# A change to a kernel

A Trainium2 kernel in Tile. Each change is traced through the code before it is run; then its result is given, and at the end why.

## The reference

~~~python
import jax
import jax.numpy as jnp
from jax import lax
import numpy as np
D_MODEL = 1024
BATCH = 1
SEQ = 512
DEPTH = 2
CHUNK = 64
N_META = 16
N_HEADS_A = 8
HEAD_DIM = 64
D_A = N_HEADS_A * HEAD_DIM
N_IDX_HEADS = 8
IDX_DIM = HEAD_DIM
TOPK_MAX = 256
POOL_WINDOWS = (2, 4, 8, 16)
N_POOL_GROUPS = len(POOL_WINDOWS)
D_B = D_MODEL // 2
POOL_GROUP_DIM = D_B // N_POOL_GROUPS
Q_BLOCK = 128
ROPE_THETA = 10000.0
EPS = 1e-6
NEG_INF = -1e30
IN_WIDTHS = (D_A, HEAD_DIM, HEAD_DIM, D_A, D_B, D_B, N_IDX_HEADS * IDX_DIM, IDX_DIM, N_IDX_HEADS, 2 * D_MODEL)
D_IN = sum(IN_WIDTHS)
kernel_name = 'hybrid_dsa_pool_gated_block'
def rms_norm(x, g):
    xf = x.astype(jnp.float32)
    y = xf * lax.rsqrt(jnp.mean(xf * xf, axis=-1, keepdims=True) + EPS)
    return (y * g.astype(jnp.float32)).astype(x.dtype)
def rope_tables(length, dim):
    inv_freq = 1.0 / (ROPE_THETA ** (jnp.arange(0, dim, 2, dtype=jnp.float32) / dim))
    ang = jnp.arange(length, dtype=jnp.float32)[:, None] * inv_freq[None, :]
    ang = jnp.concatenate([ang, ang], axis=-1)
    return jnp.cos(ang), jnp.sin(ang)
def apply_rope(x, cos, sin):
    half = x.shape[-1] // 2
    xf = x.astype(jnp.float32)
    rot = jnp.concatenate([-xf[..., half:], xf[..., :half]], axis=-1)
    return (xf * cos + rot * sin).astype(x.dtype)
def chunk_id(pos):
    return jnp.where(pos < N_META, 0, 1 + (pos - N_META) // CHUNK)
def indexer_sparse_attention(q, k, v, q_idx, k_idx, w_idx, k_top):
    B, T = q.shape[0], q.shape[1]
    n_blk = -(-T // Q_BLOCK)
    t_pad = n_blk * Q_BLOCK
    def to_blocks(a):
        a = jnp.pad(a, [(0, 0), (0, t_pad - T)] + [(0, 0)] * (a.ndim - 2))
        return jnp.moveaxis(a.reshape((B, n_blk, Q_BLOCK) + a.shape[2:]), 1, 0)
    key_chunk = chunk_id(jnp.arange(T))
    query_chunk = chunk_id(jnp.arange(t_pad)).reshape(n_blk, Q_BLOCK)
    k_idx_f = k_idx.astype(jnp.float32)
    idx_scale = (N_IDX_HEADS ** -0.5) * (IDX_DIM ** -0.5)
    attn_scale = HEAD_DIM ** -0.5
    gather = jax.vmap(lambda table, ids: table[ids])
    def one_block(args):
        qb, qib, wib, qcb = args
        s = jnp.einsum('bqhd,bkd->bqhk', qib.astype(jnp.float32), k_idx_f)
        score = jnp.einsum('bqhk,bqh->bqk', jax.nn.relu(s), wib.astype(jnp.float32) * idx_scale)
        visible = key_chunk[None, :] <= qcb[:, None]
        score = jnp.where(visible[None], score, NEG_INF)
        _, sel = lax.top_k(score, k_top)
        valid = key_chunk[sel] <= qcb[None, :, None]
        kg = gather(k, sel)
        vg = gather(v, sel)
        logits = jnp.einsum('bqhd,bqkd->bqhk', qb, kg).astype(jnp.float32) * attn_scale
        logits = jnp.where(valid[:, :, None, :], logits, NEG_INF)
        p = jax.nn.softmax(logits, axis=-1).astype(vg.dtype)
        return jnp.einsum('bqhk,bqkd->bqhd', p, vg)
    out = lax.map(one_block, (to_blocks(q), to_blocks(q_idx), to_blocks(w_idx), query_chunk))
    return jnp.moveaxis(out, 0, 1).reshape(B, t_pad, N_HEADS_A, HEAD_DIM)[:, :T]
def multiscale_pool(u, pool_w, pool_b, pool_s):
    B, T, C = u.shape
    G = POOL_GROUP_DIM
    uf = u.astype(jnp.float32)
    cs = jnp.concatenate([jnp.zeros((B, 1, C), jnp.float32), jnp.cumsum(uf, axis=1)], axis=1)
    t1 = jnp.arange(1, T + 1, dtype=jnp.float32)
    means = []
    for g, w in enumerate(POOL_WINDOWS):
        csg = cs[..., g * G:(g + 1) * G]
        lag = jnp.concatenate([jnp.zeros((B, w, G), jnp.float32), csg[:, :T + 1 - w]], axis=1)
        cnt = jnp.minimum(t1, float(w))
        means.append((csg[:, 1:] - lag[:, 1:]) / cnt[None, :, None])
    pooled = (jnp.concatenate(means, axis=-1) - uf).astype(u.dtype).reshape(B, T, N_POOL_GROUPS, G)
    mixed = jnp.einsum('btgc,gcd->btgd', pooled, pool_w) + pool_b.reshape(N_POOL_GROUPS, G)
    return mixed.reshape(B, T, C) * pool_s
def hybrid_layer(x, norm_g, w_in, qn_g, kn_g, pool_w, pool_b, pool_s, w_a, w_b, w_out, cos, sin, k_top):
    B, T, _ = x.shape
    h = rms_norm(x, norm_g)
    proj = jnp.einsum('btd,de->bte', h, w_in)
    q, k, v, gate_a, u_b, gate_b, q_idx, k_idx, w_idx, merge = jnp.split(
        proj, np.cumsum(IN_WIDTHS)[:-1].tolist(), axis=-1)
    cos_h, sin_h = cos[:, None, :], sin[:, None, :]
    q = apply_rope(rms_norm(q.reshape(B, T, N_HEADS_A, HEAD_DIM), qn_g), cos_h, sin_h)
    k = apply_rope(rms_norm(k, kn_g), cos, sin)
    q_idx = apply_rope(q_idx.reshape(B, T, N_IDX_HEADS, IDX_DIM), cos_h, sin_h)
    k_idx = apply_rope(k_idx, cos, sin)
    attn = indexer_sparse_attention(q, k, v, q_idx, k_idx, w_idx, k_top).reshape(B, T, D_A)
    y_a = jnp.einsum('bte,ed->btd', attn * jax.nn.silu(gate_a), w_a)
    pooled = multiscale_pool(u_b, pool_w, pool_b, pool_s)
    y_b = jnp.einsum('bte,ed->btd', pooled * jax.nn.silu(gate_b), w_b)
    g_a, g_b = jnp.split(jax.nn.sigmoid(merge), 2, axis=-1)
    return x + jnp.einsum('btd,de->bte', g_a * y_a + g_b * y_b, w_out)
def setup_inputs(seed: int = 0) -> dict:
    key = jax.random.key(seed)
    ks = jax.random.split(key, 12)
    def nrm(k, shape, scale):
        return scale * jax.random.normal(k, shape, jnp.float32)
    return {
        'x': nrm(ks[0], (BATCH, SEQ, D_MODEL), 1.0),
        'meta_tokens': nrm(ks[1], (N_META, D_MODEL), 1.0),
        'norm_gain': 1.0 + nrm(ks[2], (DEPTH, D_MODEL), 0.05),
        'w_in': nrm(ks[3], (DEPTH, D_MODEL, D_IN), D_MODEL ** -0.5),
        'q_norm_gain': 1.0 + nrm(ks[4], (DEPTH, HEAD_DIM), 0.05),
        'k_norm_gain': 1.0 + nrm(ks[5], (DEPTH, HEAD_DIM), 0.05),
        'pool_w': nrm(ks[6], (DEPTH, N_POOL_GROUPS, POOL_GROUP_DIM, POOL_GROUP_DIM), POOL_GROUP_DIM ** -0.5),
        'pool_b': nrm(ks[7], (DEPTH, D_B), 0.02),
        'pool_scale': 1.0 + nrm(ks[8], (DEPTH, D_B), 0.1),
        'w_branch_a': nrm(ks[9], (DEPTH, D_A, D_MODEL), D_A ** -0.5),
        'w_branch_b': nrm(ks[10], (DEPTH, D_B, D_MODEL), D_B ** -0.5),
        'w_out': nrm(ks[11], (DEPTH, D_MODEL, D_MODEL), D_MODEL ** -0.5),
    }
def reference(x, meta_tokens, norm_gain, w_in, q_norm_gain, k_norm_gain, pool_w, pool_b, pool_scale,
              w_branch_a, w_branch_b, w_out):
    B, S, _ = x.shape
    k_top = min(TOPK_MAX, S // 4)
    meta = jnp.broadcast_to(meta_tokens.astype(x.dtype)[None], (B, N_META, D_MODEL))
    h = jnp.concatenate([meta, x], axis=1)
    T = S + N_META
    cos, sin = rope_tables(T, HEAD_DIM)
    for l in range(DEPTH):
        h = hybrid_layer(h, norm_gain[l], w_in[l], q_norm_gain[l], k_norm_gain[l], pool_w[l], pool_b[l],
                         pool_scale[l], w_branch_a[l], w_branch_b[l], w_out[l], cos, sin, k_top)
    return h[:, N_META:]
_drawn_inputs = setup_inputs
def setup_inputs(seed=0):
    import zlib
    import numpy as np
    out = dict(_drawn_inputs(seed))
    spreads = {}
    factors = {'q_norm_gain': 8.0, 'k_norm_gain': 8.0, 'pool_b': 6.016}
    for name, (base, spread) in spreads.items():
        noise = np.random.default_rng([zlib.crc32(name.encode()), seed]).standard_normal(out[name].shape)
        drawn = base * np.exp(spread * noise) if base else spread * noise
        out[name] = jnp.asarray(drawn.astype(out[name].dtype))
    for name, factor in factors.items():
        out[name] = (out[name] * factor).astype(out[name].dtype)
    return out
~~~

## The kernel

This version passes the check below. Parts that the changes do not touch are left out, as marked.

~~~python
from collections import deque
from contextlib import ExitStack, nullcontext
import concourse.bass as bass
import concourse.tile as tile
from concourse import mybir
from concourse._compat import with_exitstack
F32 = mybir.dt.float32
F32R = mybir.dt.float32r
AF = mybir.ActivationFunctionType
OP = mybir.AluOpType
AX = mybir.AxisListType
D = 1024
KT = D // 128
T = 528
# ... lines 15 to 22 left out
HB = 272
NCOL = 968
LB = 6
# ... lines 26 to 38 left out
LEAD = 5
# ... lines 40 to 42 left out
class Metered:
    def __init__(self, engine, cost):
        self.engine, self.cost, self.us = engine, cost, 0.0
    def __getattr__(self, name):
        fn = getattr(self.engine, name)
        def call(*a, **k):
            self.us += self.cost(name, *a)
            return fn(*a, **k)
        return call
def cols(ap):
# ... lines 53 to 56 left out
def pe_cost(name, out, a, b):
    if name == "transpose":
        return 0.082 if a.dtype == F32R else 0.107
    n = cols(b)
# ... lines 61 to 63 left out
def dve_cost(name, out, a=None, *rest):
    if name == "memset":
        return 0.1
    n = max(cols(out), cols(a))
    return 0.15 + n * (0.00052 if name in ("tensor_copy", "tensor_scalar") else 0.00104)
@with_exitstack
def tile_block(ctx: ExitStack, tc: tile.TileContext, x, meta, w_in, pool_w, w_a, w_b, w_out, rows, hgain, c_tab, out):
    nc = tc.nc
    act, gp = nc.scalar, nc.gpsimd
    pe, dve = Metered(nc.tensor, pe_cost), Metered(nc.vector, dve_cost)
    one = ctx.enter_context(tc.tile_pool(name="one", bufs=1))
    wpool = ctx.enter_context(tc.tile_pool(name="wpool", bufs=2))
    tmp = ctx.enter_context(tc.tile_pool(name="tmp", bufs=2))
    psum = ctx.enter_context(tc.tile_pool(name="psum", bufs=4, space=bass.MemoryType.PSUM))
    ctx.enter_context(tc.manual_schedule(engines={mybir.EngineType.PE, mybir.EngineType.DVE}))
    def f(ap):
        return ap.bitcast(F32)
# ... lines 81 to 83 left out
    def w_rows(w, c0, cols):
        return w.rearrange("(k p) e -> p k e", p=128)[:, :, c0:c0 + cols]
    chunks = []
    mixed, by_dma = set(), set()
    for l in range(2):
        wi = w_rows(w_in[l], 0, w_in.shape[2])
        chunks.append([(wi[:, :, 512:640], 0), (wi[:, :, 2688:2816], 128)])
# ... lines 91 to 97 left out
        chunks += [[(w_rows(w_a[l], c, 512), 0)] for c in (0, 512)]
        chunks += [[(w_rows(w_out[l], c, 256), 0)] for c in (0, 256, 512, 768)]
    W = {"load": 0, "prep": 0, "use": 0}
    raws, ready = {}, {}
    def w_load():
        c = W["load"]
        if c >= len(chunks):
            return
        W["load"] += 1
        kt = chunks[c][0][0].shape[1]
# ... lines 108 to 114 stand in the diff
    prep_q = deque()
    hold = [10 ** 6]
    popped = [0]
    progress = {}
    def prep_one():
        popped[0] += 1
        prep_q.popleft()()
    def w_tile():
        return wpool.tile([128, 1024], F32R, tag="w", name="w", bufs=8)
    def w_prep_enqueue(eng=dve):
        c = W["prep"]
        if c >= len(chunks):
            return
        W["prep"] += 1
        kt = chunks[c][0][0].shape[1]
        cols = 2048 // kt
        ready[c] = {}
        if c in mixed:
            prep_q.extend(mixed_prep(c))
            return
        parts = ready[c] = ([], [])
        def split(which):
            t = w_tile().rearrange("p (k e) -> p k e", e=cols)
            parts[which].extend(t[:, k] for k in range(kt // 2))
            return t
        his = {}
        def high(s):
            his[s] = split(0)
            act.copy(his[s], raws[c][s])
        def low(s):
            eng.tensor_sub(split(1), raws[c][s], f(his[s]))
            if s == 1:
                del raws[c]
                w_load()
        def second():
            low(0)
            high(1)
        def minus(s):
            t = split(1)
            act.activation(t, raws[c][s], AF.Copy, scale=-1.0)
            gp.dma_start(t, raws[c][s], accum_op=OP.add)
        def plus(s):
            t = split(0)
            act.copy(t, raws[c][s])
            if s == 1:
                del raws[c]
                w_load()
        if c in by_dma:
            prep_q.extend((lambda: minus(0), lambda: minus(1), lambda: plus(0), lambda: plus(1)))
        else:
            prep_q.extend((lambda: high(0), second, lambda: low(1)))
# ... lines 166 to 172 stand in the diff
            ops[n] = t
# ... lines 174 to 207 stand in the diff
            def item():
# ... lines 209 to 217 stand in the diff
    def chunk(ahead=True):
        flush_prep()
        c = W["use"]
        W["use"] += 1
        if ahead:
            w_prep_enqueue()
        return ready.pop(c)
    pend = deque()
    fill = deque()
    count = [0]
    rate = [1]
    def later(fn, n=2):
        pend.append((count[0] + n, fn))
    def pump(n=1):
        for _ in range(n):
            while fill:
# ... lines 234 to 236 left out
                except StopIteration:
                    fill.popleft()
    credit = [0.0]
    sel = deque()
# ... lines 241 to 246 left out
    def group_done():
# ... lines 248 to 253 left out
        if prep_q and hold[0]:
            hold[0] -= 1
# ... lines 256 to 260 left out
        while spare[0] > 0 and sel:
# ... lines 262 to 264 left out
            except StopIteration:
                sel.popleft()
            spare[0] -= dve.us - before
        seen[1] = dve.us
    def flush():
        while pend:
            pend.popleft()[1]()
    def drain():
        while fill:
# ... lines 274 to 277 left out
    act.activation(warm, ones, AF.Exp)
    idle = tmp.tile([128, 544], F32R, tag="L", name="idle", bufs=LB)
    gp.memset(f(idle), 0.0)
    gp.tensor_copy(idle[:, :512], f(idle[:, :512]))
    def spin(n):
        ps = bank("d")
        for _ in range(n):
            pe.matmul(ps[:, :512], idle[:, :128], idle[:, :512], start=True, stop=True)
    spin(W0)
    consts = one.tile([128, NCOL], F32, name="consts")
# ... lines 288 to 294 stand in the diff
    dma(par, rows)
    dma(xt[:, 0, :], x[0, 0:128, :])
    dma(xt[:, 1, :], x[0, 128:256, :])
    w_load()
    for t in range(2, 4):
        dma(xt[:, t, :], x[0, t * 128:(t + 1) * 128, :])
    dma(consts[:, 128:], c_tab[:, 128:])
    dma(gains, bass.AP(tensor=hgain.tensor, offset=hgain.offset, ap=[[0, 128], [128, 2], [64, 2], [1, 64]]))
    w_load()
    ident = consts[:, 0:128]
# ... lines 305 to 310 left out
    act.copy(identr, ident)
    mhalf = one.tile([128, 1], F32, name="mhalf")
    dve.memset(mhalf, -0.5)
    parT = one.tile([128, 32], F32, name="parT")
    psc = one.tile([128, 8], F32, name="psc")
    RES = [one.tile([128, KT, T], F32, tag="R", name="res")]
    dram = ctx.enter_context(tc.tile_pool(name="dram", bufs=1, space=bass.MemoryType.DRAM))
    KK = one.tile([128, 2, T], F32R, name="KK")
# ... lines 319 to 328 left out
    def small(n, name):
        return tmp.tile([128, n], F32, tag=f"sm{n}", name=name, bufs=6)
    def sheet(n, name):
        if n > HB:
            return tmp.tile([128, 544], F32, tag="L", name=name, bufs=LB)
        return tmp.tile([128, HB], F32, tag="tt", name=name, bufs=6)
    def tables(l):
        gk = tmp.tile([128, 64], F32, tag="gk", name="gk", bufs=1)
        gp.tensor_scalar(gk, gains[:, 1, l], -0.125, None, op0=OP.mult)
        gq = gains[:, 0, l]
        def bc(g):
            return g[:, None, :].to_broadcast([128, 5, 64])
        def sw(g):
            return g.rearrange("p (a d) -> p a d", a=2)[:, None, ::-1, :].to_broadcast([128, 5, 2, 32])
        s4 = stab.rearrange("p t (a d) -> p t a d", a=2)
        for tab, g, w in ((Ck, gk, Sk), (Cq, gq, Sq)):
            gp.tensor_tensor(tab, ctab, bc(g), op=OP.mult)
            gp.tensor_tensor(w.rearrange("p t (a d) -> p t a d", a=2), s4, sw(g), op=OP.mult)
    def inv_rms(o, i, eng=gp):
        half = mhalf[:o.shape[0], :1].to_broadcast(list(o.shape))
        if i is not None:
            eng.tensor_scalar(o, i, EPS, None, op0=OP.add)
        gp.tensor_tensor(o, o, half, op=OP.pow)
# ... lines 352 to 374 stand in the diff
        ps = bank("d")
        for h in H:
            for k in range(KT):
                pe.matmul(ps[:m, :e], h[:, k, s:s + m], w[0][k][:, :e], start=k == 0 and h is hhi, stop=False)
                if h is hlo and k == 3:
                    half_done()
        for k in range(KT):
            pe.matmul(ps[:m, :e], hhi[:, k, s:s + m], w[1][k][:, :e], start=False, stop=k == KT - 1)
        return ps
    def tok_trio(w, mid):
        hi, lo = H
        pss = [bank("v"), bank("d"), bank("d")]
        first, last_ = range(KT // 2), range(KT // 2, KT)
        for a, b, ks in ((hi, w[0], first), (lo, w[0], first), (hi, w[0], last_), (lo, w[0], last_),
                         (hi, w[1], range(KT))):
            if a is hi and ks is last_:
                mid()
            for k in ks:
                for t in range(3):
                    s, m = TOK[t]
                    pe.matmul(pss[t][:m, :KV], a[:, k, s:s + m], b[k][:, :KV], start=a is hi and b is w[0] and k == 0,
                              stop=b is w[1] and k == KT - 1)
        return pss
    def dense(w, mt_, a, n, rhs=H, kt=KT, late=False):
        ps = bank("d")
        c = slice(mt_ * 128, (mt_ + 1) * 128)
        steps = [(w[0], r, k) for k in range(kt) for r in rhs] + [(w[1], rhs[0], k) for k in range(kt)]
        if late:
            steps.sort(key=lambda e: e[1] is rhs[1])
        parts = max(n * kt // 1024, 1)
# ... lines 405 to 411 left out
    def kv_post(l, t, ps):
        s, m = TOK[t]
        p2 = ps[:m, :256].rearrange("p (g c) -> p g c", g=2)[:, :, 0:64]
        sq = tmp.tile([128, 64], F32, tag="tt", name="sq", bufs=6)
        ss = small(1, "ss")
        act.activation(sq[:m], ps[:m, 0:64], AF.Square, scale=HD ** -0.5, accum_out=ss[:m])
        rk = small(1, "rk")
        inv_rms(rk[:m], ss[:m])
        t1 = tmp.tile([128, HB], F32, tag="tt", name="t1", bufs=6)
        t2 = tmp.tile([128, HB], F32, tag="tt", name="t2", bufs=6)
        v1 = t1[:m, :128].rearrange("p (g d) -> p g d", g=2)
# ... lines 423 to 427 left out
        if t:
            act.activation(V[:, t - 1, :], ps[:, 64:128], AF.Copy, scale=0.5)
            act.activation(wab[:, t - 1], ps[:, 192:200], AF.Abs, scale=IDX_SCALE)
            act.activation(wsg[:, t - 1], ps[:, 192:200], AF.Sign, scale=-1.0 if t == 1 else 1.0)
        else:
            act.activation(VM, ps[:m, 64:128], AF.Copy, scale=0.5)
# ... lines 434 to 438 left out
            later(meta_values, 3)
        gp.tensor_tensor(t1[:m, :128], t1[:m, :128], t2[:m, :128], op=OP.add)
        ks = tmp.tile([128, 4, 128], F32R, tag="P", name="ks", bufs=3)
        k4 = ks[:m].rearrange("p (g a) (b d) -> p g a b d", g=2, b=2)
        b1 = v1[:, :, None, :].to_broadcast([m, 2, 2, 64])
# ... lines 444 to 458 left out
    def q_post(t, ps, normed, dst):
        s, m = TOK[t]
        p3 = ps[:m, :256].rearrange("p (h d) -> p h d", h=4)
        t1 = tmp.tile([128, HB], F32, tag="tt", name="t1", bufs=6)
        t2 = tmp.tile([128, HB], F32, tag="tt", name="t2", bufs=6)
        v1 = t1[:m, :256].rearrange("p (h d) -> p h d", h=4)
        C, S = (Cq[:m, t], Sq[:m, t]) if normed else (ctab[:m, t], stab[:m, t])
# ... lines 466 to 477 left out
            qs = tmp.tile([128, 544], F32R, tag="L", name="qs", bufs=LB)[:, :512].rearrange("p (h c) -> p h c", h=4)
# ... lines 479 to 495 left out
    def index_steps(i, g, qS):
        n = NK[i]
        for hh in range(4):
            h = 4 * g + hh
            r = tmp.tile([128, 544], F32, tag="L", name="r", bufs=LB)
            for o, w in KPARTS[i]:
# ... lines 502 to 505 left out
                act.activation(r[:, n - 1::-1] if i == 0 else r[:, o:o + e], ps[:, :e], AF.Relu,
                               scale=wab[:, i, h:h + 1])
# ... lines 508 to 539 left out
    QS = {}
    SIL = {}
    split_q = []
    def attention(ensure):
# ... lines 544 to 558 left out
        def soft(u):
# ... lines 560 to 562 left out
            L = {}
            for hh, pi, o, w, ps in st[u]:
                if pi == 0:
                    L[hh] = tmp.tile([128, 544], F32, tag="L", name="lt", bufs=LB)
# ... lines 567 to 574 left out
        def scale(u):
            i, j = divmod(u, 4)
            n = NK[i]
            L, sm = st[u]
# ... lines 579 to 584 left out
        def turn(u):
            i = u // 4
            L = st[u]
# ... lines 588 to 599 left out
        def values(u):
# ... lines 601 to 603 left out
            for bs, pt in st.pop(u):
# ... lines 605 to 608 left out
        def meta_turn(i):
            tp = bank("a")
            pe.transpose(tp[:, :128], pms[i].rearrange("p h c -> p (h c)"), ident)
            pt = tmp.tile([128, 128], F32, tag="ptm", name="ptm", bufs=1)
            act.copy(pt, tp[:, :128])
# ... lines 614 to 618 left out
        def gated(i):
            s = TOK[i + 1][0]
            dst = SIL["a"][:, :, s:s + 128]
            dve.tensor_tensor(dst, pvs[i].rearrange("p (a c) -> p a c", a=4), dst, op=OP.mult)
            split_q.append((s, 128))
        for u in range(-1, 17):
            if u + 1 < 16:
                logits(u + 1)
            if 0 <= u < 16:
                scale(u)
# ... lines 629 to 643 left out
    def meta_attn(qm):
# ... lines 645 to 650 left out
        lt = tmp.tile([128, 544], F32, tag="L", name="lt", bufs=LB)
        dve.tensor_reduce(mn, ps[:, :16], axis=AX.X, op=OP.min)
        act.activation(lt[:, :16], ps[:, :16], AF.Exp, scale=-1.0, bias=mn, accum_out=sm)
# ... lines 654 to 659 left out
        pe.transpose(tp[:16, :128], lt[:, :16], ident)
        pt = tmp.tile([128, 4, 2, 16], F32, tag="P", name="pt", bufs=3)
        act.copy(pt[:16], tp[:16, :128].rearrange("p (a b c) -> p a b c", a=4, b=2))
        yield
        pv = bank("v")
        for p in range(2):
            pe.matmul(pv[64 * p:64 * p + 64, :64], VM, pt[:16, :, p, :], start=True, stop=True)
        yield
        dst = SIL["a"][:, :, 0:16]
# ... lines 669 to 728 stand in the diff
            ops = ready[c]
            w_prep_enqueue()
            bs = [bank("d") for _ in range(3)]
            U, S, X = (bs[r] for r in ROLES[q % 3])
            done = [0]
            def product(ps, name, start):
                while progress[c] <= NEEDS[name]:
                    prep_one()
                B, wt = operands[name], ops[name]
                for k in range(4):
                    for e, (x, y) in enumerate(((0, 0), (0, 1), (1, 0))):
                        pe.matmul(ps[:, :n2], wt[:, x, k], B(y, k), start=start and k == e == 0,
                                  stop=k == 3 and e == 2, skip_group_check=True)
# ... lines 742 to 748 stand in the diff
                cs = slice(s0 + t * n2, s0 + (t + 1) * n2)
                if q < 4:
                    th = src if in_sheet else sheet(n2, "th")[:, :n2]
                    act.activation(th, src, AF.Tanh, scale=0.5)
# ... lines 753 to 759 stand in the diff
                gate(eh, t, o, True)
            def out(ps, name):
                o = sheet(n2, name)[:, :n2]
                act.copy(o, ps[:, :n2])
# ... lines 764 to 770 stand in the diff
            product(X, "a12", True)
            end()
            product(U, "s2", False)
            u = out(U, "u2")
            total(0, 0, X, p1)
            end()
            product(S, "s1", True)
            p5 = out(S, "p5")
            end()
            product(U, "s3", False)
            total(1, 1, U, p5)
            end()
            product(S, "s4", False)
            if q == 7:
                alos()
            end()
            product(U, "a22", False)
            total(0, 1, S, u)
            gate(1, 0, U[:, :n2], False)
# ... lines 790 to 799 stand in the diff
        for t in ts_:
            s, m = TOK[t]
            src = mt if t == 0 else xt[:, t - 1, :]
            with tc.issue_after(after) if after else nullcontext():
                act.activation(junk[:m], src, AF.Square, scale=D ** -0.5, accum_out=ss0[:m, t:t + 1])
        for c in (slice(0, 2), slice(2, 3)) if hf == 0 else (slice(3, 5),):
            inv_rms(rstd[:, c], ss0[:, c])
        for t in ts_:
            s, m = TOK[t]
            src = mt if t == 0 else xt[:, t - 1, :]
            kk = KT if t == 0 else 4
            for k0 in range(0, KT, kk):
                tp = bank("v" if t == 0 else "a")
                for k in range(kk):
                    c = (k0 + k) * 128
                    pe.transpose(tp[:, k * m:(k + 1) * m], src[:, c:c + 128], ident[:m, :m])
                (act.copy if (t, k0) == (2, 0) else dve.tensor_copy)(
                    RES[0][:, k0:k0 + kk, s:s + m], tp[:, :kk * m].rearrange("p (k c) -> p k c", k=kk))
    tp = bank("d")
    pe.transpose(tp[:, :32], par, ident[:32, :32])
    dve.tensor_copy(parT, tp[:, :32])
    dve.tensor_scalar(psc, parT[:, 24:32], 0.5, None, op0=OP.mult)
    x_half(0)
    w_prep_enqueue(gp)
    flush_prep()
    halved = norm_half(0, 0, rstd, LAG0, ())
    def second_x():
        x_half(1, halved)
        tables(0)
    hooks = {0: second_x, 1: lambda: norm_half(0, 1, rstd, LAG1)}
    for l in range(2):
        full = [(0, 0, HB, 0), (1, HB, T - HB, 0)]
        halves = full if l == 0 else [(1, 16, T - 16, 0)]
        wk = chunk()
# ... lines 834 to 840 stand in the diff
        pss = tok_trio(wk, hooks[0])
        flush_prep()
        w = chunk(ahead=False)
        for t in range(3):
            later(lambda t=t, ps=pss[t]: kv_post(l, t, ps), 1)
        group_done()
        hooks[1]()
        for what, t in (("q", 1), ("q", 2), ("k", 3), ("k", 4), ("q", 3), ("q", 4)):
            if what == "k":
                ps = tok_group(t, wk, KV)
                later(lambda t=t, ps=ps: kv_post(l, t, ps), 1)
            else:
                index_queries(t, 0, w)
            group_done()
# ... lines 855 to 863 stand in the diff
            w = chunk()
            for t in range(0 if l == 0 else 1, 5):
# ... lines 866 to 878 stand in the diff
            for mi in range(2):
                j = 2 * c + mi
                for hf, a, n, o in halves:
                    ps = dense(w, mi, a, n)
                    th = sheet(n, "th")
                    act.activation(th[:, :n], ps[:, :n], AF.Tanh, scale=0.5)
# ... lines 885 to 891 stand in the diff
        def finish(j, u, cur):
            dve.scalar_tensor_tensor(cur[:, 16:544], cur[:, 16:544], 1.0 / (2 << j), u[:, 16:544], op0=OP.mult,
                                     op1=OP.subtract)
        def mix(j, u, pj, l=l, pw=pw, sb=sb, mhi=mhi, mlo=mlo, halves=halves):
            b = parT[:, 16 + 4 * l + j:17 + 4 * l + j]
            s = psc[:, 4 * l + j:4 * l + j + 1]
            pss = []
            for hf, a, n, o in halves:
                ps = bank("a")
                pe.matmul(ps[:, :n], pw[:, j, :], pj[:, 16 + a:16 + a + n], start=True, stop=True)
                pss.append(ps)
            def second():
                for (hf, a, n, o), ps in zip(halves, pss):
                    d = sb[:, j, a:a + n]
                    dve.scalar_tensor_tensor(d, ps[:, :n], b, d, op0=OP.add, op1=OP.mult)
                    act.activation(mhi[:, j, a:a + n], d, AF.Copy, scale=s)
            def third():
                for hf, a, n, o in halves:
                    dve.scalar_tensor_tensor(mlo[:, j, a:a + n], sb[:, j, a:a + n], s, f(mhi[:, j, a:a + n]),
                                             op0=OP.mult, op1=OP.subtract)
            later(second, 1)
            later(third, 2)
        drain()
        for c in (1, 0):
            w = chunk()
            for mi in (1, 0):
                j = 2 * c + mi
                u = tmp.tile([128, 544], F32, tag="L", name="u", bufs=LB)
                gp.memset(u[:, 0:16], 0.0)
                for hf, a, n, o in full:
                    ps = dense(w, mi, a, n)
                    act.copy(u[:, 16 + a:16 + a + n], ps[:, :n])
                    group_done()
                cur, other = u, None
                for e in range(j + 1):
                    d = 1 << e
                    lo_ = 2 * d - 1
                    nxt = other if other is not None else tmp.tile([128, 544], F32, tag="L", name="us", bufs=LB)
                    gp.tensor_tensor(nxt[:, lo_:544], cur[:, lo_:544], cur[:, lo_ - d:544 - d], op=OP.add)
                    other = cur if cur is not u else None
                    cur = nxt
                gp.tensor_tensor(cur[:, 16:32], cur[:, 16:32], rect[:, j, :], op=OP.mult)
                later(lambda j=j, u=u, cur=cur: finish(j, u, cur), UF + j // 2)
                later(lambda j=j, u=u, cur=cur: mix(j, u, cur), UF + 1 + j // 2)
        zb = one.tile([128, KT, T], F32, tag="C", name="zb")
        ta = {}
        queries(0)
        sa = one.tile([128, 4, T], F32, tag="D", name="sila")
        SIL["a"] = sa
        for c in range(2):
            w = chunk()
            for mi in range(2):
                j = 2 * c + mi
                for hf, a, n, o in halves:
                    ps = dense(w, mi, a, n)
                    th = sheet(n, "th")
                    act.activation(th[:, :n], ps[:, :n], AF.Tanh, scale=0.5)
                    later(lambda th=th, ps=ps, j=j, a=a, n=n: dve.scalar_tensor_tensor(
                        sa[:, j, a:a + n], th[:, :n], 1.0, ps[:, :n], op0=OP.add, op1=OP.mult), 1)
                    group_done()
        queries(1)
        def attend():
            def ensure(i):
                while len(sel) > (1 if i < 2 else 0):
                    try:
                        next(sel[0])
                    except StopIteration:
                        sel.popleft()
            yield from attention(ensure)
            if l == 0:
# ... lines 962 to 982 stand in the diff
        alo_q = []
        def splits():
            while split_q:
                a, n = split_q.pop(0)
                act.copy(ahi[:, :, a:a + n], sa[:, :, a:a + n])
                alo_q.append((a, n))
        def alos():
# ... lines 990 to 1002 stand in the diff
                j = 4 * c + mi
                for hf, a, n, o in (halves if l == 0 else [(0, 16, HB - 16, 0), (1, HB, T - HB, 0)]):
                    ps = dense(w, mi, a, n, (ahi, alo), 4, True)
                    d = ta[j][:, a:a + n]
                    dve.scalar_tensor_tensor(d, d, 1.0, ps[:, :n], op0=OP.add, op1=OP.mult)
                    dve.tensor_add(d, d, zb[:, j, a:a + n])
                    act.copy(hhi[:, j, a:a + n], d)
                    gp.tensor_sub(hlo[:, j, a:a + n], d, f(hhi[:, j, a:a + n]))
                    if hf:
                        group_done()
                if c == 0:
                    if mi == 0:
                        RES[0] = one.tile([128, KT, T], F32, tag="R", name="res")
                    for k in (2 * mi, 2 * mi + 1):
                        dma(RES[0][:, k, :], kept[:, k, :])
        if l == 0:
            sq = tmp.tile([128, 544], F32, tag="L", name="sqs", bufs=LB)
            mm = one.tile([128, 5], F32, name="msq")
            dve.memset(mm, 1.0)
            def out_group(w, mi, j, halves):
                for hf, a, n, o in halves:
                    ps = dense(w, mi, a, n)
                    d = RES[0][:, j, a:a + n]
                    dve.scalar_tensor_tensor(d, ps[:, :n], 0.5, d, op0=OP.mult, op1=OP.add)
                    if j == 0:
                        act.activation(sq[:, a:a + n], d, AF.Square, scale=D ** -0.5)
                    elif j < KT - 1:
                        t = tmp.tile([128, HB], F32, tag="tt", name="tq", bufs=6)
                        act.activation(t[:, :n], d, AF.Square, scale=D ** -0.5)
                        gp.tensor_tensor(sq[:, a:a + n], sq[:, a:a + n], t[:, :n], op=OP.add)
                    else:
                        t = last[hf] = tmp.tile([128, HB], F32, tag="tt", name="tl", bufs=6)
                        act.activation(t[:, :n], d, AF.Square, scale=D ** -0.5)
                    group_done()
            last = {}
            def stats(hf):
                sp = bank("a")
                for t in ((0, 1, 2) if hf == 0 else (3, 4)):
                    s, m = TOK[t]
                    o = s - hf * HB
                    pe.matmul(sp[:m, t:t + 1], sq[:, s:s + m], ones, start=True, stop=False)
                    pe.matmul(sp[:m, t:t + 1], last[hf][:, o:o + m], ones, start=False, stop=True)
                c = slice(0, 3) if hf == 0 else slice(3, 5)
                for m, cc in ((16, slice(0, 1)), (128, slice(1, 3))) if hf == 0 else ((128, c),):
                    dve.tensor_scalar(mm[:m, cc], sp[:m, cc], EPS, None, op0=OP.add)
                inv_rms(mm[:, c], None)
            for c in range(2):
                w = chunk()
                for mi in range(2):
                    out_group(w, mi, 2 * c + mi, halves)
# ... lines 1053 to 1055 left out
            for hs in (halves[:1], halves[1:]):
                for c, w in ((2, w2), (3, w3)):
                    for mi in range(2):
                        out_group(w, mi, 2 * c + mi, hs)
                    if c == 2 and hs[0][0] == 1:
                        w_prep_enqueue()
                if hs[0][0] == 0:
                    later(lambda: stats(0), 1)
                    later(lambda: norm_half(1, 0, mm, LAG2), 2)
            hooks = {0: lambda: stats(1), 1: lambda: norm_half(1, 1, mm, LAG3)}
        else:
            for c in range(4):
                w = chunk()
                for t in range(1, 5):
                    s, m = TOK[t]
                    hf = 0 if t <= 2 else 1
# ... lines 1072 to 1087 left out
_OUT = (1, 512, 1024)
# ... lines 1089 to 1111 left out
def kernel(**inputs):
# ... lines 1113 to 1121 left out
    for name, a in given:
        arrays[f"in_{name}_dram"] = a
        args.append(nc.dram_tensor(f"in_{name}_dram", a.shape, mybir.dt.from_np(a.dtype), kind="ExternalInput").ap())
    args.append(nc.dram_tensor("out_0_dram", _OUT, F32, kind="ExternalOutput").ap())
# ... lines 1126 to 1129 left out
~~~

## The check

Each version is built for the chip and then run in the instruction-level simulator with its race detector on. The run must end, and the outputs must be finite and agree with the reference within bounds. A version can fail by a data race, a semaphore race, a deadlock, NaN or inf, wrong values, a read of memory that it has not written, or a refusal by the build. The simulator fills memory that was never written with NaN and refuses most reads of bytes that still belong to an earlier tile. Tile gives a tile its slot at its first write; tiles of one tag take their slots in the order in which the code first writes them, while other ready work may be reordered; a deadlock over slots is found when the kernel is built.

## Change 1, to the kernel above

~~~diff
--- before.py
+++ after.py
@@ -108,7 +108,7 @@
         cols = 2048 // kt
         raws[c] = []
         for s in range(2):
-            r = wpool.tile([128, kt // 2, cols], F32, tag="raw", name="raw", bufs=3)
+            r = wpool.tile([128, kt // 2, cols], F32, tag="raw", name="raw", bufs=4)
             for src, o in chunks[c]:
                 nc.sync.dma_start(r[:, :, o:o + src.shape[2]], src[:, s * kt // 2:(s + 1) * kt // 2, :])
             raws[c].append(r)
@@ -166,7 +166,7 @@
     def mixed_prep(c):
         r0, r1 = raws[c]
         blk = {"a11": r0[:, :, 0:128], "a21": r0[:, :, 128:256], "a12": r1[:, :, 0:128], "a22": r1[:, :, 128:256]}
-        src = {"a11": "a11", "a12": "a12", "a22": "a22", "s3": "a11", "s2": "a11", "s1": "a21", "s4": "a12"}
+        src = {"a11": "a11", "a12": "a12", "a22": "a22", "s3": "a11", "s2": "s2", "s1": "a21", "s4": "a12"}
         ops = ready[c]
         def hi(n):
             t = w_tile().rearrange("p (s k e) -> p s k e", s=2, k=4)
@@ -174,34 +174,37 @@
             act.copy(t[:, 0], blk[src[n]])
         def lo(n):
             dve.tensor_sub(ops[n][:, 1], blk[src[n]], f(ops[n][:, 0]))
-        def mix(eng, n, x, y, op):
-            eng.tensor_tensor(blk[src[n]], blk[src[x]], blk[src[y]], op=op)
+        def mix(eng, to, x, y, op):
+            eng.tensor_tensor(blk[to], blk[x], blk[y], op=op)
         def i0():
             hi("a11")
         def i1():
             lo("a11")
-            mix(gp, "s3", "a11", "a21b", OP.subtract)
+            mix(gp, "a11", "a11", "a21", OP.subtract)
+            hi("a12")
         def i2():
+            lo("a12")
+            blk["s2"] = tmp.tile([128, 544], F32, tag="L", name="s2", bufs=LB)[:, :512].rearrange(
+                "p (k e) -> p k e", k=4)
+            mix(dve, "s2", "a22", "a11", OP.subtract)
+            mix(gp, "a21", "a21", "a22", OP.add)
+        def i3():
+            hi("s2")
+        def i4():
+            lo("s2")
+            mix(dve, "a12", "a12", "s2", OP.subtract)
+            hi("s1")
+        def i5():
+            lo("s1")
             hi("s3")
-            hi("a12")
-            mix(gp, "s1", "a21b", "a22", OP.add)
-        def i3():
+        def i6():
             lo("s3")
-            lo("a12")
-            mix(dve, "s2", "a22", "s3", OP.subtract)
-            hi("s1")
-        def i4():
-            lo("s1")
-            hi("s2")
-        def i5():
-            lo("s2")
-            mix(dve, "s4", "a12", "s2", OP.subtract)
-            hi("a22")
-        def i6():
-            lo("a22")
             hi("s4")
         def i7():
             lo("s4")
+            hi("a22")
+        def i8():
+            lo("a22")
             del raws[c]
             w_load()
         def counted(fn):
@@ -209,9 +212,8 @@
                 fn()
                 progress[c] += 1
             return item
-        src["a21b"] = "a21"
         progress[c] = 0
-        return [counted(fn) for fn in (i0, i1, i2, i3, i4, i5, i6, i7)]
+        return [counted(fn) for fn in (i0, i1, i2, i3, i4, i5, i6, i7, i8)]
     def flush_prep():
         while prep_q:
             prep_one()
@@ -288,7 +290,8 @@
     par = one.tile([32, 128], F32, name="par")
     gains = one.tile([128, 2, 2, 64], F32, name="gains")
     xt = one.tile([128, 4, D], F32, tag="C", name="xt")
-    mt = one.tile([16, D], F32, tag="Alo", name="mt")
+    start = one.tile([128, 2, D], F32, tag="D", name="start")
+    junk, mt = start[:, 0, :], start[:16, 1, :]
     dma = nc.sync.dma_start
     dma(consts[:, :128], c_tab[:, :128])
     dma(mt, meta)
@@ -352,23 +355,25 @@
     hhi = one.tile([128, KT, T], F32R, name="hhi")
     hlo = one.tile([128, KT, T], F32R, name="hlo")
     H = hhi, hlo
+    NF = [None]
     def norm_half(l, hf, rstd, lag=1, pool=(1, 3, 5, 7)):
         a, n = (0, HB) if hf == 0 else (HB, T - HB)
         rb = bank("a")
         for t in ((0, 1, 2) if hf == 0 else (3, 4)):
             s, m = TOK[t]
             pe.transpose(rb[:, s - a:s - a + m], rstd[:m, t:t + 1].to_broadcast([m, 128]), ident[:m, :m])
-        ts_ = {}
+        if hf == 0:
+            NF[0] = [one.tile([128, 4, T], F32, tag=tag, name="nf") for tag in ("Ahi", "Alo")]
+        nf = [NF[0][k // 4][:, k % 4, a:a + n] for k in range(KT)]
         for k in range(KT + lag):
             if k < KT:
-                t = ts_[k] = tmp.tile([128, 544], F32, tag="L", name="t", bufs=LB)
-                dve.scalar_tensor_tensor(t[:, :n], RES[0][:, k, a:a + n], parT[:, l * 8 + k:l * 8 + k + 1], rb[:, :n],
+                t = nf[k]
+                dve.scalar_tensor_tensor(t, RES[0][:, k, a:a + n], parT[:, l * 8 + k:l * 8 + k + 1], rb[:, :n],
                                          op0=OP.mult, op1=OP.mult)
-                end = act.copy(hhi[:, k, a:a + n], t[:, :n])
+                end = act.copy(hhi[:, k, a:a + n], t)
             if k >= lag:
                 j = k - lag
-                t = ts_.pop(j)
-                (gp if j in pool else dve).tensor_sub(hlo[:, j, a:a + n], t[:, :n], f(hhi[:, j, a:a + n]))
+                (gp if j in pool else dve).tensor_sub(hlo[:, j, a:a + n], nf[j], f(hhi[:, j, a:a + n]))
         return end.ins
     def tok_group(t, w, e=256):
         s, m = TOK[t]
@@ -669,60 +674,65 @@
         dve.tensor_tensor(dst, pv[:, :64].rearrange("p (a c) -> p a c", a=4), dst, op=OP.mult)
         split_q.append((0, 16))
         yield
-    def sums_of_h(s0, n2):
+    def sums_of_h(l, s0, n2):
         ts_ = one.tile([128, 2, 2, 4, T // 2], F32R, tag="R", name="hsum")
-        t1_ = one.tile([128, 2, 4, T // 2], F32R, tag="Alo", name="hsum1")
-        x1 = [tmp.tile([128, 2, n2], F32, tag="B", name="x1", bufs=9) for _ in range(2)]
-        full = slice(s0, s0 + 2 * n2)
         c0, c1 = slice(s0, s0 + n2), slice(s0 + n2, s0 + 2 * n2)
-        ab, xs = {}, {}
-        def whole(i):
-            for k in (i, i + 4):
-                t = ab[k] = tmp.tile([128, 544], F32, tag="L", name="hsheet", bufs=LB)
-                gp.tensor_tensor(t[:, :2 * n2], f(hhi[:, k, full]), f(hlo[:, k, full]), op=OP.add)
-        def dest(n, i, s):
-            if n == 4:
-                return H[s][:, i, c1]
-            return ts_[:, n - 2, s, i, :n2]
-        def sums(i):
-            a, b = ab.pop(i), ab.pop(i + 4)
-            a0, a1, b0, b1 = a[:, :n2], a[:, n2:2 * n2], b[:, :n2], b[:, n2:2 * n2]
-            t1 = x1[i // 2][:, i % 2]
-            t = {n: sheet(n2, f"x{n}")[:, :n2] for n in (3, 2, 4)}
-            dve.tensor_tensor(t1, a1, a0, op=OP.subtract)
-            dve.tensor_tensor(t[3], b1, a1, op=OP.subtract)
-            dve.tensor_tensor(t[2], b1, t1, op=OP.subtract)
-            dve.tensor_tensor(t[4], b0, t[2], op=OP.subtract)
-            for n in (3, 2, 4):
-                act.copy(dest(n, i, 0), t[n])
-            xs[i] = t
-        def lows(i):
-            for n, t in xs.pop(i).items():
-                dve.tensor_sub(dest(n, i, 1), t, f(dest(n, i, 0)))
+        far = dram.tile([128, 2, 2, 2, n2], F32, name=f"far{l}")
+        nf = NF[0]
+        t1_ = []
+        def sums(g):
+            k = slice(2 * g, 2 * g + 2)
+            a0, a1, b0, b1 = nf[0][:, k, c0], nf[0][:, k, c1], nf[1][:, k, c0], nf[1][:, k, c1]
+            dve.tensor_tensor(a0, a1, a0, op=OP.subtract)
+            dve.tensor_tensor(a1, b1, a1, op=OP.subtract)
+            dve.tensor_tensor(b1, b1, a0, op=OP.subtract)
+            dma(far[:, 0, g], a0)
+            act.copy(ts_[:, 1, 0, k, :n2], a1)
+            act.copy(ts_[:, 0, 0, k, :n2], b1)
+        def lows(g):
+            k = slice(2 * g, 2 * g + 2)
+            a1, b0, b1 = nf[0][:, k, c1], nf[1][:, k, c0], nf[1][:, k, c1]
+            dve.tensor_tensor(b0, b0, b1, op=OP.subtract)
+            dma(far[:, 1, g], b0)
+            dve.tensor_sub(ts_[:, 1, 1, k, :n2], a1, f(ts_[:, 1, 0, k, :n2]))
+            dve.tensor_sub(ts_[:, 0, 1, k, :n2], b1, f(ts_[:, 0, 0, k, :n2]))
+        back = {}
+        def fetch(w, g):
+            t = back[w, g] = tmp.tile([128, 544], F32, tag="L", name="hsheet", bufs=LB)[:, :2 * n2].rearrange(
+                "p (k c) -> p k c", k=2)
+            dma(t, far[:, w, g])
+        def high(w, g):
+            if w == 0 and not t1_:
+                t1_.append(one.tile([128, 2, 4, T // 2], F32R, tag="Alo", name="hsum1"))
+            k = slice(2 * g, 2 * g + 2)
+            act.copy(H[0][:, k, c1] if w else t1_[0][:, 0, k, :n2], back[w, g])
+        def low(w, g):
+            k = slice(2 * g, 2 * g + 2)
+            hi, lo = [H[s][:, k, c1] if w else t1_[0][:, s, k, :n2] for s in range(2)]
+            dve.tensor_sub(lo, back.pop((w, g)), f(hi))
+        early = deque([lambda: sums(0), lambda: lows(0), lambda: sums(1), lambda: lows(1)])
+        late = deque([lambda: fetch(1, 0), lambda: fetch(1, 1), lambda: high(1, 0), lambda: low(1, 0),
+                      lambda: high(1, 1), lambda: low(1, 1), lambda: fetch(0, 0), lambda: fetch(0, 1)])
         def last_sum():
             for g in range(2):
-                act.copy(t1_[:, 0, 2 * g:2 * g + 2, :n2], x1[g])
+                high(0, g)
             for g in range(2):
-                dve.tensor_sub(t1_[:, 1, 2 * g:2 * g + 2, :n2], x1[g], f(t1_[:, 0, 2 * g:2 * g + 2, :n2]))
-        plan = {16: ((1, 5, 8, 12), (4, 8, 11, 15), (5, 9, 12, 16)), 8: ((1, 3, 4, 6), (2, 4, 6, 7), (3, 5, 7, 8))}
-        def step(n, slots):
-            for fn, when in zip((lows, sums, whole), plan[slots][::-1]):
-                if n in when:
-                    fn(when.index(n))
+                low(0, g)
         operands = {
             "a11": lambda s, k: H[s][:, k, c0],
             "a12": lambda s, k: H[s][:, 4 + k, c0],
             "s4": lambda s, k: H[s][:, 4 + k, c1],
-            "s1": lambda s, k: t1_[:, s, k, :n2],
+            "s1": lambda s, k: t1_[0][:, s, k, :n2],
             "s2": lambda s, k: ts_[:, 0, s, k, :n2],
             "s3": lambda s, k: ts_[:, 1, s, k, :n2],
             "a22": lambda s, k: H[s][:, k, c1],
         }
-        return step, last_sum, operands
+        return early, late, last_sum, operands
     ROLES = [(0, 1, 2), (2, 0, 1), (1, 2, 0)]
-    NEEDS = {"a11": 1, "a12": 3, "s2": 5, "s1": 4, "s3": 3, "s4": 7, "a22": 6}
+    NEEDS = {"a11": 1, "a12": 2, "s2": 4, "s1": 5, "s3": 6, "s4": 7, "a22": 8}
     def mix_gates(zb, ta, s0, n2, operands, splits, alos):
-        base = popped[0]
+        base = popped[0] - progress[W["use"]]
+        end_ = [None]
         for q in range(8):
             c = W["use"]
             W["use"] += 1
@@ -742,7 +752,7 @@
             def end():
                 done[0] += 1
                 group_done()
-                if popped[0] < base + 8 * q + done[0] + LEAD and prep_q:
+                while prep_q and popped[0] < base + 9 * q + LEAD + done[0] * 9 // 7:
                     prep_one()
             def gate(eh, t, src, in_sheet):
                 j = 2 * q + eh
@@ -753,7 +763,7 @@
                     d = zb[:, j, cs]
                     later(lambda: dve.scalar_tensor_tensor(d, th, 1.0, d, op0=OP.add, op1=OP.mult), 2)
                 else:
-                    act.activation(ta[j - KT][:, cs], src, AF.Tanh, scale=0.5)
+                    end_[0] = act.activation(ta[j - KT][:, cs], src, AF.Tanh, scale=0.5).ins
             def total(eh, t, ps, part):
                 o = sheet(n2, "c")[:, :n2]
                 dve.tensor_tensor(o, ps[:, :n2], part, op=OP.add)
@@ -764,7 +774,7 @@
                 return o
             if q >= 4:
                 for j in (2 * q - KT, 2 * q + 1 - KT):
-                    ta[j] = tmp.tile([128, T], F32, tag="B", name="ta", bufs=9)
+                    ta[j] = tmp.tile([128, T], F32, tag="B", name="ta", bufs=8)
             product(U, "a11", True)
             p1 = out(U, "p1")
             end()
@@ -790,10 +800,10 @@
             end()
             splits()
             ready.pop(c)
+        return end_[0]
     ss0 = one.tile([128, 5], F32, name="ss0")
     rstd = one.tile([128, 5], F32, name="rstd0")
     dve.memset(ss0, 1.0)
-    junk = one.tile([128, D], F32, tag="Ahi", name="junk")
     def x_half(hf, after=None):
         a, n = (0, HB) if hf == 0 else (HB, T - HB)
         ts_ = (0, 1, 2) if hf == 0 else (3, 4)
@@ -834,7 +844,7 @@
         KI[0] = one.tile([128, 2, T], F32R, tag="C", name="KI")
         rate[0] = R_IDX
         def index_queries(t, g, w):
-            qi = tmp.tile([128, 4, 128], F32R, tag="B", name="qi", bufs=9)
+            qi = tmp.tile([128, 4, 128], F32R, tag="B", name="qi", bufs=8)
             ps = tok_group(t, w)
             later(lambda: q_post(t, ps, False, qi), 1)
             later(lambda: fill.append(index_steps(t - 1, g, qi)), FI)
@@ -855,9 +865,14 @@
             if (what, t) == ("k", 4):
                 w_prep_enqueue()
         w = chunk()
+        kept = dram.tile([128, KT, T], F32, name=f"kept{l}")
         for t in range(1, 5):
             index_queries(t, 1, w)
+            for k in (2 * t - 2, 2 * t - 1):
+                dma(kept[:, k, :], RES[0][:, k, :])
             group_done()
+        s0, n2 = (0, T // 2) if l == 0 else (16, (T - 16) // 2)
+        early, late, last_sum, operands = sums_of_h(l, s0, n2)
         if l == 0:
             qm = one.tile([128, NH, 16], F32R, name="qm")
         def queries(g):
@@ -866,13 +881,10 @@
                 if t == 0:
                     dst = qm[:, 4 * g:4 * g + 4, :]
                 else:
-                    dst = QS[t - 1, g] = tmp.tile([128, 4, 128], F32R, tag="B", name="qq", bufs=9)
+                    dst = QS[t - 1, g] = tmp.tile([128, 4, 128], F32R, tag="B", name="qq", bufs=8)
                 ps = tok_group(t, w)
                 later(lambda t=t, ps=ps, dst=dst: q_post(t, ps, True, dst), 1)
                 group_done()
-        kept = dram.tile([128, KT, T], F32, name=f"kept{l}")
-        for k in range(KT):
-            later(lambda k=k, kept=kept, r=RES[0]: dma(kept[:, k, :], r[:, k, :]), 1 + k)
         sb = one.tile([128, 4, T], F32, tag="D", name="silb")
         for c in range(2):
             w = chunk()
@@ -885,7 +897,9 @@
                     later(lambda th=th, ps=ps, j=j, a=a, n=n: dve.scalar_tensor_tensor(
                         sb[:, j, a:a + n], th[:, :n], 1.0, ps[:, :n], op0=OP.add, op1=OP.mult), 1)
                     group_done()
-        pw = one.tile([128, 4, 128], F32, tag="pw", name="pw")
+                    if hf and early:
+                        early.popleft()()
+        pw = tmp.tile([128, 4, 128], F32, tag="B", name="pw", bufs=8)
         nc.sync.dma_start(pw, pool_w[l].rearrange("g c d -> c g d"))
         mhi = one.tile([128, 4, T], F32R, tag="Ahi", name="mhi")
         mlo = one.tile([128, 4, T], F32R, tag="Alo", name="mlo")
@@ -962,21 +976,19 @@
                 yield from meta_attn(qm)
         fill.append(attend())
         rate[0] = R_ATT[l]
-        s0, n2 = (0, T // 2) if l == 0 else (16, (T - 16) // 2)
-        sums, last_sum, operands = sums_of_h(s0, n2)
         for c in range(2):
             w = chunk()
             if c == 1:
-                hold[0] = 4
+                hold[0] = 5
             for mi in range(4):
                 j = 4 * c + mi
                 for hf, a, n, o in halves:
                     ps = dense(w, mi, a, n, (mhi, mlo), 4)
                     act.copy(zb[:, j, a:a + n], ps[:, :n])
-                    sums((c * 4 + mi) * len(halves) + (hf if l == 0 else 0), 8 * len(halves))
+                    if late and (l == 1 or hf):
+                        late.popleft()()
                     group_done() if hf else half_done()
         hold[0] = 10 ** 6
-        sums(8 * len(halves), 8 * len(halves))
         last_sum()
         ahi = one.tile([128, 4, T], F32R, tag="Ahi", name="ahi")
         alo = one.tile([128, 4, T], F32R, tag="Alo", name="alo")
@@ -990,13 +1002,14 @@
             while alo_q:
                 a, n = alo_q.pop(0)
                 dve.tensor_sub(alo[:, :, a:a + n], sa[:, :, a:a + n], f(ahi[:, :, a:a + n]))
-        mix_gates(zb, ta, s0, n2, operands, splits, alos)
+        gates_end = mix_gates(zb, ta, s0, n2, operands, splits, alos)
         drain()
         splits()
         alos()
         flush()
         if l == 0:
-            tables(1)
+            with tc.issue_after(gates_end):
+                tables(1)
         for c in range(2):
             w = chunk()
             for mi in range(4):
~~~

### Trace

1. Hunks in order.
 - `raw` goes from bufs 3 to 4.
 - `mixed_prep` has a new order, nine items, and an `s2` tile in tag `L`.
 - `junk` and `mt` become slices of `start`, tag `D`.
 - `norm_half` keeps its fp32 results in two `nf` tiles, tags `Ahi` and `Alo`.
 - `sums_of_h` works in place on those, spills two sums to DRAM tile `far`, and returns `early` and `late`.
 - `NEEDS`, `base` and the pop rule in `end()` change.
 - `B` goes from 9 to 8 bufs, and `pw` moves into it.
 - The `kept` DMAs move earlier, `hold` becomes 5, and `tables(1)` sits under `issue_after`.

2. Space. A `raw` tile is 1024 fp32 = 4096 B, so the extra slot adds 4096 B. `B` slots are 528*4 = 2112 B; one fewer, plus the removed `pw` tag (2048 B), saves 4160 B. `start` is 8192 B under a `D` slot of 8448 B. Each `nf` is 8448 B, as is `mhi`. `hsum` is 16*264*4 = 16896 B, the same as `res`. The net is 64 B less.

3. Mixed weights, algebra. Old: s3 = a11-a21, s1 = a21+a22, s2 = a22-s3, s4 = a12-s2. New i1 writes a11-a21 into block a11 after `lo("a11")`. i2 writes s2 = a22 - block a11 into the new tile, then a21+a22 into block a21. i4 writes a12-s2 into block a12, after `lo("a12")` in i2. Does a block die before its split? s3 is split in i5/i6 from block a11, which nothing writes after i1. s4 is split in i6/i7, and a22 in i7/i8 is untouched. `[:, :512]` viewed as (4, 128) matches `[128,4,128]`. The s2 block is written by `mix(dve, "s2", ...)` before `hi("s2")`. The values agree.

4. `NEEDS`. The lows fall in a11:i1, a12:i2, s2:i4, s1:i5, s3:i6, s4:i7, a22:i8. The loop `while progress[c] <= NEEDS[name]` with 1, 2, 4, 5, 6, 7, 8 runs each low's item first.

5. `w` slots, 8 of them. Tiles after n items: 1,2,2,3,4,5,6,7,7. Before the gates, hold 5 permits i0 to i4, four tiles, next to the four of the plain `w_b` chunk: 8. In a gate chunk the pops reach `5 + done*9//7`. At done=1 there are 6 pops, 5 tiles, 1 consumed. At done=3, 8 pops, 7 tiles, 3 consumed. At done=4, 10 pops, 8 tiles, 4 consumed. At done=7, 14 pops: all 7 of this chunk consumed, 4 of the next held. The product order a11,a12,s2,s1,s3,s4,a22 equals the `hi` order, so tiles free in the order they are taken. Never above 8 live.

6. `base = popped[0] - progress[W["use"]]` is read before `W["use"]` advances, and that chunk was enqueued by the last `chunk()`, so the key exists. In q=7 the pops run into the `w_a` chunk's items; the loop tests `prep_q` and stops when it is empty.

7. `start`. The first write is `dma(mt, meta)`; `x_half` reads `mt` and writes `junk` on a disjoint slice. The next `D` tile is `silb`, first written in layer 0's gate phase, after both `x_half` calls. Two-dimensional slices suit both uses.

8. `nf` lifetime. Layer 0: written in both halves of `norm_half`, read by the hi copy, the lo subtraction and `early`. `early` has four entries, popped under `if hf and early`: 2 chunks * 2 mi * one hf=1 = 4 in either layer. So every reader is traced before `mhi` and `mlo` get their first writes in `second`/`third`. Layer 1: the new `nf` pair comes after all `w_a` products with `ahi`/`alo`. `sums_of_h` takes `NF[0]` after `hooks[1]()`, so the pair is complete. Columns 0:272 and 272:528 cover c0 and c1.

9. In-place sums. a0:=a1-a0 (t1), a1:=b1-a1 (x3, with a1 still original), b1:=b1-t1 (x2), then in `lows` b0:=b0-b1 (x4). These are the old four formulas. x3 goes to `ts_[:,1]` and x2 to `ts_[:,0]`, the old `n-2` index. `far[:,0]` holds t1 and `far[:,1]` holds x4. Exact in-place operands have matching elements, unlike the shifted overlap that the VectorE page warns of.

10. `far` and `back`. Could a fetch overtake the spill? The Trainium skill's DMA page says two DMAs on one queue are not ordered without a completion wait. `far` is a DRAM pool tile, so the dependency is tracked and gets its semaphore. The view is 2*264 = 528 of 544 columns, all written by the fetch. `late` has 8 entries; 8 pops come under `l == 1 or hf`. High and low of w=1 follow their fetches; both w=0 fetches precede `last_sum`.

11. Overwrites. `high(1,g)` writes H[0] rows 0..3 at c1, and `low` the same rows of H[1]. The last projections from H are `queries(1)`, before this phase; the a22 operand wants exactly x4 there. `hsum1` in `Alo` is created lazily inside `last_sum`, after every `mlo` product, and `alo` is first written after its s1 use in q=7.

12. `R`. `kept` takes k = 2t-2, 2t-1 for t=1..4, all eight rows, before `hsum` is first written. The norm reads of `RES` are earlier too, and the `Alo`-tagged `hsum1` does not touch `R`.

13. `B` with 8 slots. Eight `qi` fill it; `pw` waits for one, and `drain()` empties the index work before the pooling matmuls. Eight `qq` follow; `pw` is free after the last `mix`, a few groups into `queries(0)` or the silu groups. `ta` then needs all eight slots by q=7, where nine had left one spare. Can ACT wait on a `qq` that attention has not consumed? By q=4 two must be free, by q=7 all. The pacing constants are left out. A late `logits(15)` would delay the last tanh but leave PE only a short remainder before `drain()`. No printed cycle follows, though this is a real deadlock exposure.

14. `L` with 6 slots. The new holders are s2 (i2 to i4) and two `hsheet`; the old code held two `hsheet` as well. Attention seems to hold about four. The peak can reach seven, so a fetch may wait for a `turn`; that `turn` does not read the fetched tile and stands ahead of `last_sum`. In the gates the count is five. The helper lines are left out, so no closed cycle can be shown.

15. `issue_after(gates_end)`: `gates_end` is an ACT instruction, set in every q>=4; `tables` traces GpSimd work, so no edge is added. The data order on `Ck` and the others remains tracked.

16. Weighing. Values, counts and lifetimes agree in every printed line. The riskiest new access is the in-place reuse of `nf` and its spill, closed by the tracked `far` tile and the four `early` pops ahead of `mhi`. The remaining risk is a slot deadlock in `B` or `L`, possible but not shown. The forecast is that the version will pass.

Verdict before the run: it passes the check (chance of passing: 77 in 100).

### Result

The version passed the check.

## Why change 1 passed

A near version produced NaN or inf:

~~~text
NonfiniteError: far1_6226 has 65536 nan elements, 100%
~~~

From that version to this one:

~~~diff
--- before.py
+++ after.py
@@ -898,5 +898,5 @@
                         sb[:, j, a:a + n], th[:, :n], 1.0, ps[:, :n], op0=OP.add, op1=OP.mult), 1)
                     group_done()
-                    if j and early:
+                    if hf and early:
                         early.popleft()()
         pw = tmp.tile([128, 4, 128], F32, tag="B", name="pw", bufs=8)
~~~

The easiest place to break is the tie between `early` and the reads of `far`. `early` holds four closures: `sums(0)`, `lows(0)`, `sums(1)`, `lows(1)`. Only `lows(1)` runs `dma(far[:, 1, g], b0)` for g = 1, and nothing drains `early` later. `fetch(1, 1)` in `late` then reads that block.

`if hf and early` pops once per `j` in both layers, because each `halves` list has exactly one entry with hf = 1. That gives 2 × 2 × 1 = 4 pops.

The near version's `if j and early` skips j = 0. Layer 0 has two halves, so it still gets six chances. Layer 1 has only `(1, 16, T - 16, 0)`, so it gets three, and `lows(1)` is left in the deque.

The message fits. It names `far1`, the layer 1 tile, and 65536 = 128 × 2 × 256 is one `far[:, w, g]` block at n2 = (528 - 16) / 2 = 256, 100% NaN. The likely read is `fetch(1, 1)`, though the message does not name the instruction. The low parts of `hsum` for g = 1 would be unwritten too.

The deciding rule is the checker's: memory never written holds NaN. The pop counts come from the code.

On a chip. No chip run of this version is shown, and a pass in the simulator leaves that open.

The trace in hindsight. The forecast was right. Step 8 decided it: it counts "2 chunks * 2 mi * one hf=1 = 4 in either layer" against four entries, the count that the near version misses in layer 1. It used the count for `nf` lifetimes. Step 10 covered the order of spill and fetch but did not say that `lows(1)` is the only writer of the block `fetch(1, 1)` reads.

Steps 13 and 14 rested on left-out pacing and attention lines: "about four" and "The peak can reach seven" are guesses. The pass settles that `B` with 8 slots and `L` with 6 build without a slot deadlock; it does not confirm those counts.

To carry over. When work is moved into a deque popped inside another loop, count the pops for each layer's actual loop list against the entries, and name for each later read the one entry that writes its bytes.
